# A change to a kernel

A Trainium2 kernel in raw Bass. Each change is traced through the code before it is run; then its result is given, and at the end why.

## The inputs

From the reference program:

~~~python
D_MODEL = 1024
BATCH = 1
SEQ = 1024
DEPTH = 1
CHUNK = 64
POOL_WIDTH = D_MODEL // 2
POOL_WINDOWS = (2, 4, 8, 16)
N_POOL_GROUPS = len(POOL_WINDOWS)
POOL_GROUP = POOL_WIDTH // N_POOL_GROUPS
SB_WIDTH = D_MODEL - POOL_WIDTH
SB_HEAD_DIM = 64
SB_HEADS = SB_WIDTH // SB_HEAD_DIM
Q_BLOCK = 128
D_FF = 4 * D_MODEL
PLE_DIM = 256
IN_WIDTH = POOL_WIDTH + 3 * SB_WIDTH
EPS = 1e-6
MLA_HEADS = 8
MLA_Q_RANK = 384
MLA_KV_RANK = 256
MLA_NOPE = 64
MLA_ROPE = 32
MLA_V = 64
MLA_SCALE = 1.0 / math.sqrt(MLA_NOPE + MLA_ROPE)
ROPE_THETA = 10000.0
FOX_HEADS = 8
FOX_DIM = 64
FOX_SCALE = 1.0 / math.sqrt(FOX_DIM)
D_FF_2 = 2816
CONV_WIDTH = 3
BLOCK_Q = 128
N_ADA = 6
IN_SPLITS = (
    MLA_Q_RANK,
    MLA_KV_RANK,
    MLA_ROPE,
    FOX_HEADS * FOX_DIM,
    FOX_HEADS * FOX_DIM,
    FOX_HEADS * FOX_DIM,
    FOX_HEADS,
    D_MODEL,
    D_MODEL,
)
D_IN = sum(IN_SPLITS)
IN_OFFSETS = tuple(int(v) for v in np.cumsum(IN_SPLITS)[:-1])
_drawn_inputs = setup_inputs
def setup_inputs(seed=0):
    out = dict(first_inputs(seed))
    for name, value in second_inputs(seed + 1).items():
        if name != "x":
            out[name + "_2"] = value
    return out
def setup_inputs(seed=0):
    import zlib
    import numpy as np
    out = dict(_drawn_inputs(seed))
    spreads = {}
    factors = {'g_ple': 3.617,
     'b_ada_2': 8.0,
     'norm_mix_g_2': 8.0,
     'q_norm_g_2': 8.0,
     'w_uq_2': 6.013,
     'kv_norm_g_2': 8.0,
     'b_forget_2': 2.967,
     'norm_ffn_g_2': 3.495,
     'conv_b_2': 23.165}
    for name, (base, spread) in spreads.items():
        noise = np.random.default_rng([zlib.crc32(name.encode()), seed]).standard_normal(out[name].shape)
        drawn = base * np.exp(spread * noise) if base else spread * noise
        out[name] = __import__('jax').numpy.asarray(drawn.astype(out[name].dtype))
    for name, factor in factors.items():
        out[name] = (out[name] * factor).astype(out[name].dtype)
    return out
~~~

## The kernel

This version passes the check below. Parts that the changes do not touch are left out, as marked.

~~~python
from contextlib import ExitStack
import concourse.bass as bass
from concourse import mybir
F32 = mybir.dt.float32
F32R = mybir.dt.float32r
I32 = mybir.dt.int32
ALU = mybir.AluOpType
ACT = mybir.ActivationFunctionType
AX = mybir.AxisListType.X
P = 128
S = 1024
D = 1024
KD = D // P
HALF = 512
# ... lines 15 to 21 left out
NOPE, ROPE = 64, 32
MLA_SCALE = (NOPE + ROPE) ** -0.5
# ... lines 24 to 32 left out
    at = 0
# ... lines 34 to 45 left out
    def __init__(self, sem, base=0):
        self.sem = sem
        self.base = base
    def at(self, n):
        return self.sem, self.base + n
# ... lines 51 to 56 left out
def _program(nc, ctx, wall, wada, x_t, p_t, c_row, cols1, cols2, b_ada, pos, consts, out):
# ... lines 58 to 64 left out
    def slots(name, first, n, dt=F32, shape=None):
        return nc.alloc_sbuf_tensor_at(name, shape or [P, n, S], dt, offset=MAIN + first * 4 * KB)
    def temp(name, first, n=1, dt=F32, shape=None):
        return nc.alloc_sbuf_tensor_at(name, shape or [P, n, S], dt, offset=TEMP + first * 4 * KB)
# ... lines 69 to 87 left out
    ident_f = ident[:, :].bitcast(F32)
    neg_ones_f = neg_ones[:, :].bitcast(F32)
    ps = ctx.enter_context(nc.psum_tensor("ps", [P, 8, HALF], F32))
    def pair(n):
        return ps[:, 2 * n:2 * n + 2, :].rearrange("p b n -> p (b n)")
# ... lines 93 to 105 left out
    tile_hi = F("tile_hi")
    tile_lo = F("tile_lo")
# ... lines 108 to 112 left out
    loaded = F("loaded")
    stored = F("stored")
    dve_step = F("dve_step")
# ... lines 116 to 121 left out
    c_full, a_done, ah_done, al_done, pv_done = F("c_full"), F("a_done"), F("ah_done"), F("al_done"), F("pv_done")
    o_free, q_split, v_split = F("o_free"), F("q_split"), F("v_split")
    score_full, max_done, exp_done, p_ready = F("score_full"), F("max_done"), F("exp_done"), F("p_ready")
    turn_full, forget_rows = F("turn_full"), [F("forget_rows_0"), F("forget_rows_1")]
# ... lines 126 to 129 left out
    def load_exp_ln():
        load = mybir.InstLoadActFuncSet(name=nc.get_next_instruction_name(), act_func_set_id=EXP_LN_TABLES)
        nc.scalar.add_instruction(load)
# ... lines 133 to 145 left out
    def split_weights(pool, g0, n):
        first, last = g0 + 1, min(g0 + n + 1, W_TOTAL)
        def split(b, slot, landed):
# ... lines 149 to 153 left out
            nc.gpsimd.tensor_tensor(w_lo[:, slot, :], w_raw[:, slot, :],
                                    w_hi[:, slot, :].bitcast(F32), ALU.subtract).then_inc(w_split, 1)
# ... lines 156 to 182 left out
    def dense(pe, g0, n, nk, per_block, x_hi, x_lo, ring=2, job0=0, x_flag=None, x_from=0):
        def turn(i):
            for u in range(2):
                if u == 0 and x_flag is not None:
                    pe.wait_ge(*x_flag.at(x_from + nk))
                use_block(pe, i * 2 + (g0 + u), (g0 + u) % 2, nk, per_block, x_hi, x_lo, 0,
                          i * (2 * per_block) + (job0 + u * per_block), job0 + u * per_block, ring)
# ... lines 190 to 251 left out
    def dve_apply(dve, src, k0, n, gain, lo_out, hi_out, o0, shift=None, done=0):
        def lo(k):
            dve.wait_ge(*tile_hi.at(done + k + 1))
            if shift is None:
                nc.vector.tensor_tensor(lo_out[:, o0 + k, :], tmp[:, k % 2, :],
                                        hi_out[:, o0 + k, :].bitcast(F32), ALU.subtract
                                        ).then_inc(tile_lo.sem, 1)
            else:
                nc.vector.scalar_tensor_tensor(
                    out=lo_out[:, o0 + k, :], in0=tmp[:, k % 2, :], scalar=shift(k),
                    in1=hi_out[:, o0 + k, :].bitcast(F32), op0=ALU.add, op1=ALU.subtract
                ).then_inc(tile_lo.sem, 1)
        for k in range(n):
            if k >= 2:
                dve.wait_ge(*tile_lo.at(done + k - 1))
# ... lines 267 to 272 left out
    def act_apply(act, n, hi_out, o0, shift=None, done=0):
        for k in range(n):
            act.wait_ge(*tile_tmp.at(done + k + 1))
            nc.scalar.activation(hi_out[:, o0 + k, :], tmp[:, k % 2, :], ACT.Identity,
                                 bias=0.0 if shift is None else shift(k)).then_inc(tile_hi.sem, 1)
# ... lines 278 to 292 left out
    with nc.Block() as block:
# ... lines 294 to 308 left out
        def _(pool):
# ... lines 310 to 313 left out
            nc.gpsimd.tensor_tensor(w_lo[:, 0, :], w_raw[:, 0, :], w_hi[:, 0, :].bitcast(F32),
                                    ALU.subtract).then_inc(w_split, 1)
# ... lines 316 to 323 left out
    with nc.Block() as block:
# ... lines 325 to 346 left out
        def _(dve):
# ... lines 348 to 351 left out
            def body(i):
                for u in range(2):
                    wait_tile(dve, i * 2 + (G + u), 1, 0, 0)
                    nc.vector.tensor_copy(at_tile(raw1, i * 2 + u), pair(u)).then_inc(pair_free.sem, 1)
# ... lines 356 to 371 left out
    with nc.Block() as block:
# ... lines 373 to 384 left out
        def _(act):
            for g in range(4):
# ... lines 387 to 389 left out
                nc.scalar.activation(d_hi[:, g % 2, :], dif[:, g % 2, :], ACT.Identity
                                     ).then_inc(tile_hi.sem, 1)
# ... lines 392 to 414 left out
        def _(dve):
            n = 0
            for g in range(4):
# ... lines 418 to 442 left out
                dve.wait_ge(*tile_hi.at(g + 1))
                nc.vector.tensor_tensor(d_lo[:, g % 2, :], dif[:, g % 2, :], d_hi[:, g % 2, :].bitcast(F32),
                                        ALU.subtract).then_inc(tile_lo.sem, 1)
            for g in range(4):
                dve.wait_ge(*act_step.at(2 * g + 2))
                nc.vector.tensor_tensor(y_lo[:, g, :], yp[:, 0, :], y_hi[:, g, :].bitcast(F32),
                                        ALU.subtract).then_inc(pair_free.sem, 1)
# ... lines 450 to 466 left out
    def o_copy(act, n, c):
        act.wait_ge(*o_free.at(n))
        nc.scalar.activation(o_low[:, 0:HALF], ps[HD:P, 6 + c, :], ACT.Copy).then_inc(evac.sem, 1)
    def o_add(dve, n, h, c, o_out, tile):
        dve.wait_ge(*evac.at(n + 1))
        dst = (o_out[h * HD:(h + 1) * HD, bass.ds(tile, 1), c * HALF:(c + 1) * HALF]
               .rearrange("q o n -> q (o n)"))
        nc.vector.tensor_tensor(dst, ps[0:HD, 6 + c, :], o_low[:, 0:HALF], ALU.add
                                ).then_inc(o_free.sem, 1)
    NS = 2 * len(STICK)
    with nc.Block() as block:
        def step(k):
            h, m = divmod(k, len(STICK))
            return (h, *STICK[m])
# ... lines 481 to 483 left out
        def _(act):
            load_exp_ln()
            def body(p):
                def soft(k):
# ... lines 488 to 493 left out
                    nc.scalar.activation(e_buf[:, k % 2, off:HALF], e_buf[:, k % 2, off:HALF], ACT.Ln,
                                         bias=1.0).then_inc(l_done.sem, 1)
                act.wait_ge(*pv_done.at(p * NS))
                for n, (t, s) in enumerate(((Q1, HD ** -0.5), (K1, 1.0))):
                    nc.scalar.activation(qk_hi[:, n, :], at_tile(raw1, p + t), ACT.Copy, scale=s
                                         ).then_inc(tile_hi.sem, 1)
                nc.scalar.activation(vs1[:, :, :, 0:HD], v_pair(v_tok1, p), ACT.Copy).then_inc(tile_hi.sem, 1)
                soft(0)
                for k in range(NS):
# ... lines 503 to 514 left out
                    act.wait_ge(*pv_done.at(p * NS + (k - 1)))
                    nc.scalar.activation(ah[:, k % 2, off:HALF], a_buf[:, k % 2, off:HALF], ACT.Identity
                                         ).then_inc(ah_done.sem, 1)
                    if j == 0:
                        act.wait_ge(*pv_done.at(p * NS + (k + 1)))
# ... lines 520 to 522 left out
        def _(dve):
            def body(p):
                def soft(k):
                    _, c, j, off = step(k)
                    cs = slice(off, HALF)
# ... lines 528 to 534 left out
                    nc.vector.tensor_copy(sph[:, k % 2, cs], sp_buf[:, k % 2, cs]).then_inc(sph_done.sem, 1)
# ... lines 536 to 539 left out
                for n, (t, s) in enumerate(((Q1, HD ** -0.5), (K1, 1.0))):
                    dve.wait_ge(*tile_hi.at(p * 3 + (n + 1)))
                    nc.vector.scalar_tensor_tensor(out=qk_lo[:, n, :], in0=at_tile(raw1, p + t), scalar=s,
                                                   in1=qk_hi[:, n, :].bitcast(F32), op0=ALU.mult,
                                                   op1=ALU.subtract).then_inc(q_split.sem, 1)
                dve.wait_ge(*tile_hi.at(p * 3 + 3))
# ... lines 546 to 583 left out
        def _(pe):
            def body(p):
# ... lines 586 to 612 left out
                def values(k):
                    h, c, j, off = step(k)
                    pe.wait_ge(*al_done.at(p * NS + (k + 1)))
                    f = first_of_chunk(k)
                    if f:
                        pe.wait_ge(*o_free.at(p * 4 + (2 * h + c - 1)))
                    for n, t in enumerate((ah, al)):
                        last = nc.tensor.matmul(ps[:, 6 + c, off:HALF], vs1[:, j, h, :],
                                                t[:, k % 2, off:HALF], start=f and n == 0,
                                                stop=j == 0 and n == 1, skip_group_check=True)
                    last.then_inc(pv_done.sem, 1)
# ... lines 624 to 643 left out
    def mix_squares(act, g0, n, sq0):
        for k in range(n):
            wait_tile(act, g0 + k, 1, 0, 0)
            act.wait_ge(*square_added.at(sq0 + k - 1))
            nc.scalar.activation(sq[:, k % 2, :], pair(k % 2), ACT.Square).then_inc(square_ready.sem, 1)
    def mix_evac(dve, n, dst, sq0, added0):
        for k in range(n):
# ... lines 651 to 657 left out
            nc.vector.tensor_copy(dst[:, k, :], pair(k % 2)).then_inc(pair_free.sem, 1)
    with nc.Block() as block:
# ... lines 660 to 669 left out
        def _(act):
# ... lines 671 to 676 left out
            for k in range(4):
# ... lines 678 to 685 left out
                nc.scalar.activation(y_hi[:, 4 + k, :], raw1[:, k, :], ACT.Identity).then_inc(tile_hi.sem, 1)
# ... lines 687 to 700 left out
        def _(dve):
# ... lines 702 to 708 left out
            for k in range(4):
# ... lines 710 to 715 left out
                dve.wait_ge(*tile_hi.at(k + 1))
                nc.vector.tensor_tensor(y_lo[:, 4 + k, :], raw1[:, k, :], y_hi[:, 4 + k, :].bitcast(F32),
                                        ALU.subtract).then_inc(tile_lo.sem, 1)
# ... lines 719 to 753 left out
    with nc.Block() as block:
# ... lines 755 to 790 left out
        def _(act):
# ... lines 792 to 795 left out
            def hidden(i, buf, j0, b, n):
                for t in range(2):
# ... lines 798 to 800 left out
                    nc.scalar.activation(h_hi[:, 2 * buf + t, :], tmp[:, t, :], ACT.Identity
                                         ).then_inc(tile_hi.sem, 1)
# ... lines 803 to 843 left out
        def _(dve):
# ... lines 845 to 853 left out
            def hidden(b, buf, n):
                for t in range(2):
                    wait_tile(dve, b + t, 1, 0, 0)
                    dve.wait_ge(*tile_lo.at(n + (8 + t - 1)))
                    nc.vector.tensor_scalar(tmp[:, t, :], pair(t), 0.0, None, ALU.max
                                            ).then_inc(pair_free.sem, 1)
                    dve.wait_ge(*tile_hi.at(n + (8 + t + 1)))
                    nc.vector.tensor_tensor(h_lo[:, 2 * buf + t, :], tmp[:, t, :],
                                            h_hi[:, 2 * buf + t, :].bitcast(F32), ALU.subtract
                                            ).then_inc(tile_lo.sem, 1)
            def add_down(b, full, a, m0):
                for u in range(2):
                    for m in range(4):
                        wait_tile(dve, b + u, 4, m, full + 3 * u)
                        nc.vector.tensor_tensor(acc[:, 4 * u + m, :], acc[:, 4 * u + m, :], pair(m % 2),
# ... lines 869 to 890 left out
    for f, n in ((stat_full, 2), (square_added, 8), (square_ready, 8), (mean_ready, 2), (rstd_ready, 4),
                 (residual_ready, 8), (evac, 8), (tile_tmp, 8), (tile_hi, 40), (tile_lo, 40), (dve_step, 8),
# ... lines 893 to 899 left out
    gate = temp("gate", 0, 2)
    GP, GG = W_AT["ple"], W_AT["gate"]
    with nc.Block() as block:
# ... lines 903 to 910 left out
        def _(act):
            act_squares(act, acc, 0, 8)
            act.wait_ge(*loaded.at(16))
            for k in range(2):
                nc.scalar.activation(p_hi[:, k, :], p_raw[:, k, :], ACT.Identity).then_inc(tile_hi.sem, 1)
            act_rstd(act, 1)
            for k in range(8):
                act.wait_ge(*residual_ready.at(k + 1))
                nc.scalar.activation(x_hi[:, k, :], res[:, k, :], ACT.Identity).then_inc(tile_hi.sem, 1)
            for m in range(8):
                wait_tile(act, GP + m // 4, 4, m % 4, 3 * (m // 4))
                act.wait_ge(*square_added.at(8 + m - 1))
                nc.scalar.activation(sq[:, m % 2, :], pair(m % 2), ACT.Square).then_inc(square_ready.sem, 1)
            act_rstd(act, 2)
            act.wait_ge(*square_added.at(16))
            def body(i):
                for u in range(2):
                    wait_tile(act, i * 2 + (GG + u), 1, 0, 0)
                    act.wait_ge(*evac.at(i * 2 + (8 + u - 1)))
                    nc.scalar.activation(gate[:, u, :], pair(u), ACT.Sigmoid).then_inc(act_step.sem, 1)
# ... lines 931 to 940 left out
        def _(dve):
            dve_sum_squares(dve, 8)
            for k in range(2):
                dve.wait_ge(*tile_hi.at(k + 1))
                nc.vector.tensor_tensor(p_lo[:, k, :], p_raw[:, k, :], p_hi[:, k, :].bitcast(F32),
                                        ALU.subtract).then_inc(tile_lo.sem, 1)
            dve_mean(dve, 1, -1.0 / D)
            dve.wait_ge(*rstd_ready.at(2))
            for k in range(8):
# ... lines 950 to 955 left out
                if k:
                    dve.wait_ge(*tile_hi.at(2 + k))
                    nc.vector.tensor_tensor(x_lo[:, k - 1, :], res[:, k - 1, :],
                                            x_hi[:, k - 1, :].bitcast(F32), ALU.subtract
                                            ).then_inc(tile_lo.sem, 1)
            dve.wait_ge(*tile_hi.at(10))
            nc.vector.tensor_tensor(x_lo[:, 7, :], res[:, 7, :], x_hi[:, 7, :].bitcast(F32), ALU.subtract
# ... lines 963 to 966 left out
            for k in range(8):
# ... lines 968 to 975 left out
                dve.wait_ge(*tile_hi.at(2 + k + 1))
                nc.vector.tensor_tensor(res[:, k, :], res[:, k, :], emb[:, k, :], ALU.add
                                        ).then_inc(pair_free.sem, 1)
    for f, n in ((loaded, 16), (square_ready, 16), (square_added, 16), (stat_full, 2), (mean_ready, 2),
                 (rstd_ready, 4), (tile_hi, 10), (tile_lo, 10), (tile_full, 6), (residual_ready, 8),
                 (evac, 16), (act_step, 8), (dve_step, 8), (pair_free, 16)):
        f.close(n)
    raw2 = slots("in2_raw", 22, 18)
# ... lines 984 to 994 left out
    with nc.Block() as block:
# ... lines 996 to 1004 left out
        def _(act):
# ... lines 1006 to 1009 left out
            def body(i):
                for u in range(2):
                    wait_tile(act, i * 2 + (G + 18 + u), 1, 0, 0)
                    act.wait_ge(*gate_stored[u].at(i * 16))
                    nc.scalar.activation(gate_out[:, u, :], pair(u), ACT.Sigmoid).then_inc(pair_free.sem, 1)
# ... lines 1015 to 1024 left out
        def _(dve):
# ... lines 1026 to 1033 left out
            def body(i):
                for u in range(2):
                    wait_tile(dve, i * 2 + (G + u), 1, 0, 0)
                    nc.vector.tensor_copy(at_tile(raw2, i * 2 + u), pair(u)).then_inc(pair_free.sem, 1)
            turns(dve, 9, body)
    for f, n in ((loaded, 16), (stored, 16), (gate_stored[0], 128), (gate_stored[1], 128), (square_ready, 8), (square_added, 8), (stat_full, 1),
                 (mean_ready, 1), (rstd_ready, 2), (tile_tmp, 8), (tile_hi, 8), (tile_lo, 8),
                 (dve_step, 1), (pair_free, 34)):
# ... lines 1042 to 1048 stand in the diff
    def nmax(n):
        return stat[:, 4 * (n % 2):4 * (n % 2) + 1]
    def psum_p(n):
        return stat[:, 4 * (n % 2) + 1:4 * (n % 2) + 2]
    def prsum(n):
        return stat[:, 4 * (n % 2) + 2:4 * (n % 2) + 3]
    def pmax(n):
        return stat[:, 4 * (n % 2) + 3:4 * (n % 2) + 4]
    def turned(q, n):
# ... lines 1058 to 1093 stand in the diff
            def body(p):
                def scores(n):
                    i, h = n % 8, n // 8
# ... lines 1097 to 1103 stand in the diff
                        ops = operands(h)
                        for q, (a, b) in enumerate(ops):
                            last = nc.tensor.matmul(dst, a[:, i * P:(i + 1) * P], b[:, ks], start=q == 0,
                                                    stop=q == len(ops) - 1)
                            if q == 0 and c == i // 4:
                                nc.tensor.matmul(dst[:, (i % 4) * P:(i % 4 + 1) * P], ident[:, :],
                                                 mask[:, :], start=False, stop=False, skip_group_check=True)
                    last.then_inc(score_full.sem, 1)
                def turn(n):
                    pe.wait_ge(*p_ready.at(p * STEPS + (n + 1)))
                    for q, (m, g) in enumerate(GROUPS):
                        if m == n:
# ... lines 1116 to 1141 stand in the diff
        def _(dve):
            def body(p):
                steps = [0]
                def top(n):
                    w = (n % 8 + 1) * P
                    dve.wait_ge(*score_full.at(p * STEPS + (n + 1)))
                    nc.vector.tensor_reduce(pmax(n), pair(n % 2)[:, 0:w], AX, ALU.max
                                            ).then_inc(dve_step.sem, 1)
                    steps[0] += 1
# ... lines 1151 to 1181 stand in the diff
        for f, n in ((max_done, STEPS), (exp_done, STEPS), (score_full, STEPS), (p_ready, STEPS),
                     (dve_step, 2 * STEPS), (turn_full, NG), (tile_hi, NG), (tile_lo, NG), (pv_done, 4),
                     (evac, 4), (o_free, 4)):
            f.close(4 * n)
    v_tok2 = slots("v_tokens_2", 16, 4, F32, [P, 8, HALF])
    fr = slice(HD, HD + 8)
# ... lines 1188 to 1195 stand in the diff
        def _(sp):
            sp.dma_start(mask_in[:, :], consts[:, 5 * P:6 * P]).then_inc(loaded.sem, 16)
        @block.scalar
        def _(act):
            act.wait_ge(*dve_step.at(2))
            nc.scalar.activation(f_l[fr, 0, :], f_x[fr, 0, :], ACT.Abs).then_inc(act_step.sem, 1)
            act.wait_ge(*act_step.at(1))
            nc.scalar.activation(f_l[fr, 0, :], f_l[fr, 0, :], ACT.Exp, scale=-1.0).then_inc(act_step.sem, 1)
            act.wait_ge(*act_step.at(2))
            nc.scalar.activation(f_l[fr, 0, :], f_l[fr, 0, :], ACT.Ln, bias=1.0).then_inc(act_step.sem, 1)
        @block.tensor
        def _(pe):
            for m in range(4):
                if m >= 2:
                    pe.wait_ge(*evac.at(m - 1))
                for b in range(8):
                    last = nc.tensor.transpose(ps[:, 2 * (m % 2) + b // 4, (b % 4) * P:(b % 4 + 1) * P],
                                               raw2[:, FV + m, b * P:(b + 1) * P], ident_f)
                last.then_inc(turn_full.sem, 1)
        @block.vector
        def _(dve):
            n = 0
            def step(ins):
                nonlocal n
                ins.then_inc(dve_step.sem, 1)
                n += 1
                return n
            step(nc.vector.memset(f_one[fr, 0, :], 1.0))
            dve.wait_ge(*dve_step.at(step(nc.vector.tensor_scalar(
                f_x[fr, 0, :], raw2[fr, KRF, :], cols[fr, COLS2["b_forget"]:COLS2["b_forget"] + 1], None,
                ALU.add))))
            step(nc.vector.memset(fs[:, :].bitcast(F32), 1.0))
            step(nc.vector.memset(fm[:, :].bitcast(F32), 1.0))
            dve.wait_ge(*loaded.at(16))
            step(nc.vector.tensor_copy(mask[:, :], mask_in[:, :]))
            for m in range(4):
                dve.wait_ge(*turn_full.at(m + 1))
                nc.vector.tensor_copy(v_tok2[:, :, m * P:(m + 1) * P],
                                      pair(m % 2).rearrange("p (b n) -> p b n", n=P)
                                      ).then_inc(evac.sem, 1)
            dve.wait_ge(*act_step.at(3))
            dve.wait_ge(*dve_step.at(step(nc.vector.scalar_tensor_tensor(
                out=f_x[fr, 0, :], in0=f_x[fr, 0, :], scalar=0.0, in1=f_l[fr, 0, :], op0=ALU.min,
                op1=ALU.subtract))))
            dve.wait_ge(*dve_step.at(step(nc.vector.tensor_tensor_scan(
                out=f_cum[fr, 0, :], data0=f_one[fr, 0, :], data1=f_x[fr, 0, :], initial=0.0, op0=ALU.mult,
                op1=ALU.add))))
            dve.wait_ge(*dve_step.at(step(nc.vector.tensor_copy(f_rows[fr, 0, :], f_cum[fr, 0, :]))))
            dve.wait_ge(*dve_step.at(step(nc.vector.tensor_tensor(
                f_rows[fr, 1, :], f_cum[fr, 0, :], f_rows[fr, 0, :].bitcast(F32), ALU.subtract))))
            for q in range(2):
                step(nc.vector.tensor_scalar(f_rows[fr, 2 + q, :], f_rows[fr, q, :].bitcast(F32), -1.0, None,
                                             ALU.mult))
            counted.append(n)
    for f, n in ((loaded, 16), (act_step, 3), (turn_full, 4), (evac, 4), (dve_step, counted.pop())):
# ... lines 1251 to 1253 left out
    vs2 = slots("fox_v_split", 20, 2, F32R, [P, 8, 2, P])
    with nc.Block() as block:
        @block.sync
        def _(sp):
            def body(p):
                for h in range(2):
                    if p:
                        sp.wait_ge(*score_full.at(p * STEPS + (8 * h - 8)))
                    r, row = 32 * h, p * 2 + (HD + h)
                    for dst, at, src in ((fs, 2, 0), (fs, 3, 1), (fm, 0, 2), (fm, 1, 3)):
# ... lines 1264 to 1267 left out
        def act_split(act, p, h):
            if h == 0:
                act.wait_ge(*pv_done.at(p * 4))
                for n, (t, sc) in enumerate(((FQ, HD ** -0.5), (FK, 1.0))):
                    nc.scalar.activation(f_hi[:, n, :], at_tile(raw2, p + t), ACT.Copy, scale=sc
                                         ).then_inc(act_step.sem, 1)
                nc.scalar.activation(vs2[:, :, :, 0:HD], v_pair(v_tok2, p), ACT.Copy
                                     ).then_inc(act_step.sem, 1)
        def dve_split(dve, p, h):
            if h == 0:
                for n, (t, sc) in enumerate(((FQ, HD ** -0.5), (FK, 1.0))):
                    dve.wait_ge(*act_step.at(p * 3 + (n + 1)))
                    nc.vector.scalar_tensor_tensor(out=f_lo[:, n, :], in0=at_tile(raw2, p + t), scalar=sc,
                                                   in1=f_hi[:, n, :].bitcast(F32), op0=ALU.mult,
                                                   op1=ALU.subtract).then_inc(q_split.sem, 1)
                dve.wait_ge(*act_step.at(p * 3 + 3))
                nc.vector.tensor_tensor(vs2[:, :, :, HD:P], v_pair(v_tok2, p),
                                        vs2[:, :, :, 0:HD].bitcast(F32), ALU.subtract
                                        ).then_inc(v_split.sem, 1)
        def pe_ready(pe, p, h):
            pe.wait_ge(*q_split.at(p * 2 + 2))
            pe.wait_ge(*v_split.at(p + 1))
            pe.wait_ge(*forget_rows[h].at(p * 64 + 64))
        def operands(h):
# ... lines 1292 to 1298 stand in the diff
        f.close(n)
    cx_hi = slots("latent_hi", 0, 5, F32R)
    cx_lo = slots("latent_lo", 5, 5, F32R)
    qm = slots("mla_q", 32, 8)
    km = slots("mla_k", 16, 4)
    vt = slots("mla_v", 10, 4)
    v_tok3 = slots("v_tokens_3", 20, 4, F32, [P, 8, HALF])
    rope_cos = slots("rope_cos", 14, 1)
    rope_sin = slots("rope_sin", 15, 1)
    pos_in = temp("positions", 0, 1, I32)
    r_a, r_b, r_c = temp("rope_a", 0, 1), temp("rope_b", 1, 1), temp("rope_c", 4, 1)
# ... lines 1310 to 1313 left out
    with nc.Block() as block:
# ... lines 1315 to 1324 left out
        def _(dve):
            n = 0
            dve.wait_ge(*loaded.at(16))
            def step(ins):
                nonlocal n
                ins.then_inc(dve_step.sem, 1)
                n += 1
                dve.wait_ge(*dve_step.at(n))
            V = nc.vector
            step(V.tensor_copy(r_b[:, 0, :], pos_in[:, 0, :]))
            step(V.tensor_scalar(r_b[:, 0, :], r_b[:, 0, :], C2("inv_freq", 0), None, ALU.mult))
            for q, (dst, turn) in enumerate(((rope_sin, 0.0), (rope_cos, 0.25))):
                step(V.tensor_scalar(r_c[:, 0, :], r_b[:, 0, :], 1.0 / TWO_PI, turn, ALU.mult, ALU.add))
                step(V.tensor_scalar(r_c[:, 0, :], r_c[:, 0, :], ROUND, None, ALU.add))
                step(V.tensor_scalar(r_c[:, 0, :], r_c[:, 0, :], ROUND, None, ALU.subtract))
                for i, part in enumerate(PI_PARTS):
                    step(V.scalar_tensor_tensor(out=dst[:, 0, :], in0=r_c[:, 0, :], scalar=-part,
                                                in1=(dst if i else r_b)[:, 0, :], op0=ALU.mult, op1=ALU.add))
                step(V.tensor_scalar(dst[:, 0, :], dst[:, 0, :], turn * TWO_PI, 3.141592, ALU.add, ALU.min))
                step(V.tensor_scalar(dst[:, 0, :], dst[:, 0, :], -3.141592, None, ALU.max))
# ... lines 1345 to 1348 left out
    with nc.Block() as block:
# ... lines 1350 to 1356 left out
        def _(act):
            act_squares(act, raw2, CQ, 3)
# ... lines 1359 to 1361 left out
            for k in range(2):
                nc.scalar.activation(sq[:, k, :], raw2[:, CKV + k, :], ACT.Square).then_inc(square_ready.sem, 1)
            act_rstd(act, 2)
            act_apply(act, 2, cx_hi, 3, done=3)
            for h in range(8):
                wait_tile(act, GQ + h // 2, 2, h % 2, h // 2)
                nc.scalar.activation(qm[0:HD, h, :], pair(h % 2)[0:HD, :], ACT.Copy).then_inc(act_step.sem, 1)
        @block.tensor
        def _(pe):
# ... lines 1371 to 1376 left out
            for m in range(4):
                pe.wait_ge(*pair_free.at(16 + m - 1))
                for b in range(8):
                    last = nc.tensor.transpose(ps[:, 2 * (m % 2) + b // 4, (b % 4) * P:(b % 4 + 1) * P],
                                               vt[:, m, b * P:(b + 1) * P], ident_f)
                last.then_inc(turn_full.sem, 1)
        @block.vector
        def _(dve):
# ... lines 1385 to 1387 left out
            dve_apply(dve, raw2, CQ, 3, lambda k: C2("q_norm", k), cx_lo, cx_hi, 0)
# ... lines 1389 to 1391 left out
            dve_apply(dve, raw2, CKV, 2, lambda k: C2("kv_norm", k), cx_lo, cx_hi, 3, done=3)
            rows, swap = slice(HD, HD + ROPE), slice(HD + ROPE, P)
            dve.wait_ge(*tile_lo.at(5))
            for h in range(8):
                wait_tile(dve, GQ + h // 2, 2, h % 2, h // 2)
                nc.vector.tensor_tensor(qm[rows, h, :], pair(h % 2)[rows, :], rope_cos[rows, 0, :], ALU.mult
# ... lines 1398 to 1401 left out
                nc.vector.tensor_tensor(r_a[rows, 0, :], pair(h % 2)[swap, :], rope_sin[swap, 0, :], ALU.mult
# ... lines 1403 to 1405 left out
                nc.vector.tensor_tensor(qm[rows, h, :], qm[rows, h, :], r_a[rows, 0, :], ALU.add
                                        ).then_inc(dve_step.sem, 1)
            for u in range(2):
                for m in range(4):
                    wait_tile(dve, GK + u, 4, m, 4 + 3 * u)
                    nc.vector.tensor_copy((km, vt)[u][:, m, :], pair(m % 2)).then_inc(pair_free.sem, 1)
            for m in range(4):
                dve.wait_ge(*turn_full.at(m + 1))
                nc.vector.tensor_copy(v_tok3[:, :, m * P:(m + 1) * P],
                                      pair(m % 2).rearrange("p (b n) -> p b n", n=P)
                                      ).then_inc(pair_free.sem, 1)
    for f, n in ((square_ready, 5), (square_added, 5), (stat_full, 2), (mean_ready, 2), (rstd_ready, 4),
                 (tile_tmp, 5), (tile_hi, 5), (tile_lo, 5), (act_step, 8), (dve_step, 16), (turn_full, 4),
# ... lines 1419 to 1423 left out
    k_in = temp("mla_k_in", 0, 1)
    r_k = temp("rope_k", 1, 1)
    vs3 = slots("mla_v_split", 28 - 4, 2, F32R, [P, 8, 2, P])
    E_ROWS = slice(0, NOPE + ROPE)
    with nc.Block() as block:
# ... lines 1429 to 1434 left out
        def _(dve):
            rows = slice(HD, HD + ROPE)
            nc.vector.tensor_tensor(r_k[rows, 0, :], raw2[0:ROPE, KRF, :], rope_cos[0:ROPE, 0, :], ALU.mult
                                    ).then_inc(dve_step.sem, 1)
            nc.vector.tensor_tensor(k_in[rows, 0, :], raw2[ROPE:2 * ROPE, KRF, :], rope_sin[ROPE:2 * ROPE, 0, :],
# ... lines 1440 to 1444 left out
            nc.vector.tensor_tensor(m_kl[rows, 0, :], r_k[rows, 0, :], m_kh[rows, 0, :].bitcast(F32),
                                    ALU.subtract).then_inc(dve_step.sem, 1)
    act_step.close(1)
    dve_step.close(4)
    with nc.Block() as block:
        def act_split3(act, p, h):
            act.wait_ge(*score_full.at(p * STEPS + 8 * h))
            act.wait_ge(*q_split.at(p * 4 + 2 * h))
            nc.scalar.activation(k_in[0:HD, 0, :], at_tile(km[h * HD:(h + 1) * HD, :, :], p), ACT.Copy
                                 ).then_inc(act_step.sem, 1)
            nc.scalar.activation(m_qh[E_ROWS, 0, :], at_tile(qm[E_ROWS, :, :], p * 2 + h), ACT.Copy
                                 ).then_inc(act_step.sem, 1)
            act.wait_ge(*act_step.at(p * 7 + (3 * h + (1 if h == 0 else 2))))
            nc.scalar.activation(m_kh[0:HD, 0, :], k_in[0:HD, 0, :], ACT.Copy).then_inc(act_step.sem, 1)
            if h == 0:
                act.wait_ge(*pv_done.at(p * 4))
                nc.scalar.activation(vs3[:, :, :, 0:HD], v_pair(v_tok3, p), ACT.Copy
                                     ).then_inc(act_step.sem, 1)
        def dve_split3(dve, p, h):
            base = 4 * h
            dve.wait_ge(*act_step.at(p * 7 + (base + 2)))
            nc.vector.tensor_tensor(m_ql[E_ROWS, 0, :], at_tile(qm[E_ROWS, :, :], p * 2 + h),
                                    m_qh[E_ROWS, 0, :].bitcast(F32), ALU.subtract).then_inc(q_split.sem, 1)
            dve.wait_ge(*act_step.at(p * 7 + (base + 3)))
            nc.vector.tensor_tensor(m_kl[0:HD, 0, :], k_in[0:HD, 0, :], m_kh[0:HD, 0, :].bitcast(F32),
                                    ALU.subtract).then_inc(q_split.sem, 1)
            if h == 0:
                dve.wait_ge(*act_step.at(p * 7 + 4))
                nc.vector.tensor_tensor(vs3[:, :, :, HD:P], v_pair(v_tok3, p),
                                        vs3[:, :, :, 0:HD].bitcast(F32), ALU.subtract
                                        ).then_inc(v_split.sem, 1)
        def pe_ready3(pe, p, h):
            pe.wait_ge(*q_split.at(p * 4 + (2 * h + 2)))
            pe.wait_ge(*v_split.at(p + 1))
# ... lines 1479 to 1485 stand in the diff
        f.close(n)
    om_hi, om_lo = slots("o_mla_hi", 0, 4, F32R), slots("o_mla_lo", 4, 4, F32R)
    of_hi, of_lo = slots("o_fox_hi", 8, 4, F32R), slots("o_fox_lo", 12, 4, F32R)
    y2_hi, y2_lo = slots("y2_hi", 16, 8, F32R), slots("y2_lo", 24, 8, F32R)
    g_in = slots("gate_in", 32, 8)
    y_t = temp("gated", 0, 4)
    G = W_AT["o2"]
    def load_gates(eng, i):
# ... lines 1494 to 1497 left out
    with nc.Block() as block:
# ... lines 1499 to 1508 left out
        def _(act):
            for k in range(4):
                nc.scalar.activation(om_hi[:, k, :], qm[:, 2 * k, :], ACT.Identity).then_inc(tile_hi.sem, 1)
            for k in range(4):
                nc.scalar.activation(of_hi[:, k, :], raw2[:, FQ + k, :], ACT.Identity).then_inc(tile_hi.sem, 1)
            for m in range(8):
                act.wait_ge(*tile_tmp.at(m + 1))
                nc.scalar.activation(y2_hi[:, m, :], y_t[:, m % 2, :], ACT.Identity).then_inc(tile_hi.sem, 1)
# ... lines 1517 to 1519 left out
        def _(pe):
            pe.wait_ge(*tile_lo.at(8))
            for i in range(4):
                for q, (a, b) in enumerate(((om_hi, om_lo), (of_hi, of_lo))):
                    use_block(pe, G + 2 * i + q, (G + q) % 2, 4, 2, a, b, 0, 4 * i + 2 * q, 2 * q, 4)
        @block.vector
        def _(dve):
            for k in range(8):
                dve.wait_ge(*tile_hi.at(k + 1))
                src, hi, lo = ((qm[:, 2 * k, :], om_hi, om_lo) if k < 4 else
                               (raw2[:, FQ + k - 4, :], of_hi, of_lo))
                nc.vector.tensor_tensor(lo[:, k % 4, :], src, hi[:, k % 4, :].bitcast(F32), ALU.subtract
                                        ).then_inc(tile_lo.sem, 1)
            for i in range(4):
                for q in range(2):
                    for m in range(2):
# ... lines 1536 to 1539 left out
                        nc.vector.tensor_tensor(y_t[:, 2 * q + m, :], pair(2 * q + m),
                                                g_in[:, 4 * (i % 2) + 2 * q + m, :], ALU.mult
                                                ).then_inc(pair_free.sem, 1)
                for m in range(2):
# ... lines 1544 to 1546 left out
                    dve.wait_ge(*tile_hi.at(8 + 2 * i + m + 1))
                    nc.vector.tensor_tensor(y2_lo[:, 2 * i + m, :], y_t[:, m, :],
                                            y2_hi[:, 2 * i + m, :].bitcast(F32), ALU.subtract
                                            ).then_inc(tile_lo.sem, 1)
    for f, n in ((gates_in[0], 64), (gates_in[1], 64), (tile_hi, 16), (tile_lo, 16), (tile_tmp, 8), (tile_full, 8), (pair_free, 16)):
# ... lines 1552 to 1555 left out
    with nc.Block() as block:
# ... lines 1557 to 1568 left out
        def _(dve):
            for k in range(8):
                wait_tile(dve, G + k, 1, 0, 0)
                nc.vector.tensor_copy(mix2[:, k, :], pair(k % 2)).then_inc(pair_free.sem, 1)
# ... lines 1573 to 1612 left out
    for f, n in ((residual_ready, 8), (square_ready, 8), (square_added, 8), (stat_full, 1), (mean_ready, 1),
                 (rstd_ready, 2), (tile_tmp, 8), (tile_hi, 8), (tile_lo, 8), (dve_step, 1), (evac, 8)):
        f.close(n)
    conv_y = temp("conv_out", 0, 3)
    with nc.Block() as block:
# ... lines 1618 to 1644 left out
        def _(act):
            def hidden(b, buf, tile0, n):
                for t in range(2):
                    for half in range(2):
                        wait_tile(act, b + 2 * t + half, 1, 0, 0)
                        act.wait_ge(*tile_lo.at(n + t))
                        nc.scalar.activation(conv_y[:, half, :], pair(half), ACT.Identity,
                                             scale=at_col(tile0 + (t + conv_col("conv2", half, 0))),
                                             bias=at_col(tile0 + (t + conv_col("conv_b", half, 0)))
# ... lines 1654 to 1657 left out
                    nc.scalar.activation(h2_hi[:, 2 * buf + t, :], conv_y[:, 1, :], ACT.Identity
                                         ).then_inc(tile_hi.sem, 1)
# ... lines 1660 to 1677 left out
        def _(dve):
            def hidden(b, buf, tile0, n):
                for t in range(2):
                    for half in range(2):
                        dve.wait_ge(*evac.at(n * 2 + (2 * t + half + 1)))
                        y, z = conv_y[:, half, :], pair(half)
                        nc.vector.scalar_tensor_tensor(
                            out=y[:, 1:S], in0=z[:, 0:S - 1],
                            scalar=at_col(tile0 + (t + conv_col("conv1", half, 0))), in1=y[:, 1:S],
                            op0=ALU.mult, op1=ALU.add).then_inc(dve_step.sem, 1)
                        dve.wait_ge(*pair_free_up(n, t, half))
                        nc.vector.scalar_tensor_tensor(
                            out=y[:, 2:S], in0=z[:, 0:S - 2],
                            scalar=at_col(tile0 + (t + conv_col("conv0", half, 0))), in1=y[:, 2:S],
# ... lines 1692 to 1696 left out
                    dve.wait_ge(*tile_hi.at(n + (t + 1)))
                    nc.vector.tensor_tensor(h2_lo[:, 2 * buf + t, :], conv_y[:, 1, :],
                                            h2_hi[:, 2 * buf + t, :].bitcast(F32), ALU.subtract
                                            ).then_inc(tile_lo.sem, 1)
            def down(i, n):
                b = i * 12 + (G + 8 + 6 * n) if not isinstance(i, int) else G + 64
                for u in range(2):
                    for m in range(4):
                        wait_tile(dve, b + u, 4, m, i * 12 + (6 * n + 3 * u))
                        nc.vector.tensor_tensor(acc2[:, 4 * u + m, :], acc2[:, 4 * u + m, :], pair(m % 2),
# ... lines 1707 to 1795 left out
    om, of = strips(a["w_o_mla_2"][0]), strips(a["w_o_fox_2"][0])
# ... lines 1797 to 1838 left out
~~~

## The check

Each version is built for the chip and then run in the instruction-level simulator with its race detector on. The run must end, and the outputs must be finite and agree with the reference within bounds. A version can fail by a data race, a semaphore race, a deadlock, NaN or inf, wrong values, a read of memory that it has not written, or a refusal by the build. The simulator fills memory that was never written with NaN and refuses most reads of bytes that still belong to an earlier tile.

## Change 1, to the kernel above

~~~diff
--- before.py
+++ after.py
@@ -1042,7 +1042,8 @@
         f.close(n)
     pt_hi = slots("p_turned_hi", 0, 4, F32R, [P, 8, HALF])
     pt_lo = slots("p_turned_lo", 4, 4, F32R, [P, 8, HALF])
-    prob = slots("prob", 8, 2)
+    pt0_hi = slots("p_turned_0_hi", 8, 2, F32R, [P, 4, HALF])
+    pt0_lo = slots("p_turned_0_lo", 14, 2, F32R, [P, 4, HALF])
     STEPS = 16
     GROUPS = [(n, g) for n in range(STEPS) for g in range((n % 8) // 4 + 1)]
     NG = len(GROUPS)
@@ -1058,36 +1059,44 @@
         return ps[:, 4 + q % 2, 0:n * P].rearrange("q (a b) -> q a b", b=P)
     def first_group(n):
         return sum(1 for m, _ in GROUPS if m < n)
-    def softmax_attention(block, scale, vs, act_split, dve_split, pe_ready, operands, o_out, o_tile,
+    def softmax_attention(block, scale, prob, vs, act_split, dve_split, pe_ready, operands, o_out, o_tile,
                           pe_extra=None, pool_part=None):
+        def turned_out(n):
+            return (pt0_hi, pt0_lo) if n % 8 < 4 else (pt_hi, pt_lo)
+        def output_due(n):
+            return (n - 6) // 4 if n >= 6 and (n - 6) % 4 == 0 else None
         @block.scalar
         def _(act):
             def body(p):
                 def exp(n):
                     w = (n % 8 + 1) * P
                     act.wait_ge(*max_done.at(p * STEPS + (n + 1)))
-                    act.wait_ge(*turn_full.at(p * NG + first_group(n - 1)))
-                    nc.scalar.activation(prob[:, n % 2, 0:w], pair(n % 2)[:, 0:w], ACT.Exp, bias=nmax(n),
+                    act.wait_ge(*turn_full.at(p * NG + (first_group(n - 2) if n >= 3 else 0)))
+                    nc.scalar.activation(prob[:, n % 3, 0:w], pair(n % 2)[:, 0:w], ACT.Exp, bias=nmax(n),
                                          scale=scale, accum_out=psum_p(n)).then_inc(exp_done.sem, 1)
+                def hi(n):
+                    act.wait_ge(*pv_done.at(p * 4 + (n // 4 - 1)))
+                    for q, (m, g) in enumerate(GROUPS):
+                        if m == n:
+                            a, b = 4 * g, min(4 * g + 4, n % 8 + 1)
+                            act.wait_ge(*turn_full.at(p * NG + (q + 1)))
+                            nc.scalar.activation(turned_out(n)[0][:, a:b, (n % 4) * P:(n % 4 + 1) * P],
+                                                 turned(q, b - a), ACT.Copy).then_inc(tile_hi.sem, 1)
+                def output(k):
+                    act.wait_ge(*pv_done.at(p * 4 + (k + 1)))
+                    o_copy(act, p * 4 + k, k % 2)
                 act_split(act, p, 0)
                 exp(0)
-                for n in range(STEPS):
+                for n in range(STEPS + 1):
                     if n + 1 < STEPS:
                         if n + 1 == 8:
                             act_split(act, p, 1)
                         exp(n + 1)
-                    if n % 4 == 0 and n:
-                        act.wait_ge(*pv_done.at(p * 4 + n // 4))
-                        o_copy(act, p * 4 + (n // 4 - 1), (n // 4 - 1) % 2)
-                    for q, (m, g) in enumerate(GROUPS):
-                        if m == n:
-                            a, b = 4 * g, min(4 * g + 4, n % 8 + 1)
-                            act.wait_ge(*turn_full.at(p * NG + (q + 1)))
-                            act.wait_ge(*pv_done.at(p * 4 + n // 4))
-                            nc.scalar.activation(pt_hi[:, a:b, (n % 4) * P:(n % 4 + 1) * P],
-                                                 turned(q, b - a), ACT.Copy).then_inc(tile_hi.sem, 1)
-                act.wait_ge(*pv_done.at(p * 4 + 4))
-                o_copy(act, p * 4 + 3, 1)
+                    if n:
+                        hi(n - 1)
+                    if output_due(n) is not None:
+                        output(output_due(n))
+                output(3)
             turns(act, 4, body)
         @block.tensor
         def _(pe):
@@ -1097,7 +1106,7 @@
                     if i == 0:
                         pe_ready(pe, p, h)
                     w = (i + 1) * P
-                    pe.wait_ge(*p_ready.at(p * STEPS + (n - 1)))
+                    pe.wait_ge(*exp_done.at(p * STEPS + (n - 1)))
                     for c in range((w + HALF - 1) // HALF):
                         ks = slice(c * HALF, min(w, (c + 1) * HALF))
                         dst = ps[:, 2 * (n % 2) + c, 0:ks.stop - ks.start]
@@ -1116,26 +1125,27 @@
                             pe.wait_ge(*tile_lo.at(p * NG + (q - 1)))
                             for t in range(4 * g, min(4 * g + 4, n % 8 + 1)):
                                 last = nc.tensor.transpose(ps[:, 4 + q % 2, (t % 4) * P:(t % 4 + 1) * P],
-                                                           prob[:, n % 2, t * P:(t + 1) * P], ident_f)
+                                                           prob[:, n % 3, t * P:(t + 1) * P], ident_f)
                             last.then_inc(turn_full.sem, 1)
                 def values(k):
                     h, c = divmod(k, 2)
-                    done = first_group(4 * k + 4)
-                    pe.wait_ge(*tile_lo.at(p * NG + done))
+                    hi, lo = turned_out(4 * k)
+                    pe.wait_ge(*tile_lo.at(p * NG + first_group(4 * k + 4)))
                     pe.wait_ge(*o_free.at(p * 4 + (k - 1)))
-                    order = [(0, pt_hi)] + [(j, t) for j in range(1, 4 * c + 4) for t in (pt_hi, pt_lo)]
-                    for q, (j, t) in enumerate(order + [(0, pt_lo)]):
+                    order = [(0, hi)] + [(j, t) for j in range(1, 4 * c + 4) for t in (hi, lo)]
+                    for q, (j, t) in enumerate(order + [(0, lo)]):
                         off = max(0, j - 4 * c) * P
                         last = nc.tensor.matmul(ps[:, 6 + c, off:HALF], vs[:, j, h, :], t[:, j, off:HALF],
                                                 start=q == 0, stop=q == len(order), skip_group_check=True)
                     last.then_inc(pv_done.sem, 1)
                 scores(0)
-                for n in range(STEPS):
+                for n in range(STEPS + 1):
                     if n + 1 < STEPS:
                         scores(n + 1)
-                    if n % 4 == 0 and n:
-                        values(n // 4 - 1)
-                    turn(n)
+                    if n:
+                        turn(n - 1)
+                    if n >= 5 and (n - 5) % 4 == 0:
+                        values((n - 5) // 4)
                 values(3)
             turns(pe, 4, body)
         @block.vector
@@ -1151,31 +1161,38 @@
                     dve.wait_ge(*dve_step.at(p * (2 * STEPS) + steps[0]))
                     nc.vector.tensor_scalar(nmax(n), pmax(n), -scale, None, ALU.mult
                                             ).then_inc(max_done.sem, 1)
-                dve_split(dve, p, 0)
-                top(0)
-                for n in range(STEPS):
-                    if n + 1 < STEPS:
-                        if n + 1 == 8:
-                            dve_split(dve, p, 1)
-                        top(n + 1)
+                def normalise(n):
                     w = (n % 8 + 1) * P
                     dve.wait_ge(*exp_done.at(p * STEPS + (n + 1)))
                     nc.vector.reciprocal(prsum(n), psum_p(n)).then_inc(dve_step.sem, 1)
                     steps[0] += 1
                     dve.wait_ge(*dve_step.at(p * (2 * STEPS) + steps[0]))
-                    nc.vector.tensor_scalar(prob[:, n % 2, 0:w], prob[:, n % 2, 0:w], prsum(n), None,
+                    nc.vector.tensor_scalar(prob[:, n % 3, 0:w], prob[:, n % 3, 0:w], prsum(n), None,
                                             ALU.mult).then_inc(p_ready.sem, 1)
-                    if n % 4 == 0 and n:
-                        k = n // 4 - 1
-                        o_add(dve, p * 4 + k, k // 2, k % 2, o_out, o_tile(p))
+                def lo(n):
+                    hi, low = turned_out(n)
                     for q, (m, g) in enumerate(GROUPS):
                         if m == n:
                             a, b = 4 * g, min(4 * g + 4, n % 8 + 1)
                             dve.wait_ge(*tile_hi.at(p * NG + (q + 1)))
                             cs = slice((n % 4) * P, (n % 4 + 1) * P)
-                            nc.vector.tensor_tensor(pt_lo[:, a:b, cs], turned(q, b - a),
-                                                    pt_hi[:, a:b, cs].bitcast(F32), ALU.subtract
+                            nc.vector.tensor_tensor(low[:, a:b, cs], turned(q, b - a),
+                                                    hi[:, a:b, cs].bitcast(F32), ALU.subtract
                                                     ).then_inc(tile_lo.sem, 1)
+                dve_split(dve, p, 0)
+                top(0)
+                for n in range(STEPS + 1):
+                    if n + 1 < STEPS:
+                        if n + 1 == 8:
+                            dve_split(dve, p, 1)
+                        top(n + 1)
+                    if n < STEPS:
+                        normalise(n)
+                    if n:
+                        lo(n - 1)
+                    if output_due(n) is not None:
+                        k = output_due(n)
+                        o_add(dve, p * 4 + k, k // 2, k % 2, o_out, o_tile(p))
                 o_add(dve, p * 4 + 3, 1, 1, o_out, o_tile(p))
             turns(dve, 4, body)
     def close_attention():
@@ -1188,8 +1205,8 @@
     f_x, f_l, f_cum = (slots(n, k, 1) for n, k in (("forget_x", 0), ("forget_l", 1), ("forget_cum", 2)))
     f_one = slots("forget_ones", 3, 1)
     f_rows = temp("forget_rows", 1, 4, F32R)
-    fs = slots("forget_stationary", 14, 1, F32R, [P, S])
-    fm = slots("forget_moving", 15, 1, F32R, [P, S])
+    fs = temp("forget_stationary", 0, 1, F32R, [P, S])
+    fm = slots("forget_moving", 36, 1, F32R, [P, S])
     mask_in = temp("mask_in", 0, 1, F32, [P, P])
     with nc.Block() as block:
         @block.sync
@@ -1292,7 +1309,7 @@
             r, f = slice(HD * h, HD * h + HD), slice(32 * h, 32 * h + 4)
             return ((f_hi[r, 0, :], f_hi[r, 1, :]), (f_hi[r, 0, :], f_lo[r, 1, :]),
                     (f_lo[r, 0, :], f_hi[r, 1, :]), (fs[f, :], fm[f, :]))
-        softmax_attention(block, 1.0, vs2, act_split, dve_split, pe_ready, operands, raw2,
+        softmax_attention(block, 1.0, slots("prob_fox", 37, 3), vs2, act_split, dve_split, pe_ready, operands, raw2,
                           lambda p: p + FQ)
     close_attention()
     for f, n in ((act_step, 12), (q_split, 8), (v_split, 4), (forget_rows[0], 256), (forget_rows[1], 256)):
@@ -1479,7 +1496,7 @@
         def operands3(h):
             return tuple((a[E_ROWS, 0, :], b[E_ROWS, 0, :])
                          for a, b in ((m_qh, m_kh), (m_qh, m_kl), (m_ql, m_kh)))
-        softmax_attention(block, MLA_SCALE, vs3, act_split3, dve_split3, pe_ready3, operands3, qm,
+        softmax_attention(block, MLA_SCALE, temp("prob_mla", 1, 3), vs3, act_split3, dve_split3, pe_ready3, operands3, qm,
                           lambda p: p * 2)
     close_attention()
     for f, n in ((act_step, 28), (q_split, 16), (v_split, 4)):
~~~

### Trace

1. Hunks in order.
- `prob` at slots 8-9 goes. `pt0_hi` takes slots 8-9 and `pt0_lo` takes slots 14-15, both [P, 4, HALF] F32R.
- `softmax_attention` takes `prob` as an argument. ACT gains `hi`, `output` and `output_due`, its loop runs `STEPS + 1` trips, and `prob` rotates over three slots.
- PE: `scores` waits on `exp_done` instead of `p_ready`, `turn` reads `n % 3`, `values` picks its buffer by `turned_out(4 * k)`, and `turn` and `values` come later.
- DVE: `normalise` and `lo` become functions, with `lo` one trip later.
- `fs` moves from slot 14 to TEMP offset 0, and `fm` moves from slot 15 to slot 36. Both are touched in the forget block and in the fox block.
- The fox `prob` is slots 37-39. The MLA `prob` is TEMP 1-3.

2. Does the score pipeline deadlock or lose a hazard? PE trip n=0 runs `scores(1)`, whose wait is `exp_done` at `n - 1` = 0. Trip 1 runs `scores(2)` with `exp_done` at 1, so exp(0) has finished with pair 0 before step 2 overwrites it. `top(0)` read the same banks earlier, and `max_done` orders it before exp(0). On trip 1, `turn(0)` needs `p_ready` 1, which `normalise(0)` gave on DVE trip 0. ACT trip 1 runs exp(2), which needs `max_done` 3, and that comes from `top(2)` after `scores(2)`. Nothing waits backwards.

3. Is a `prob` slot overwritten before its transpose? exp(3) writes slot 0, last read by `turn(0)`, and waits `turn_full` at `first_group(1)` = 1, which is that turn. In the middle, exp(9) writes slot 0 last held by step 6, and `first_group(7)` counts every group with m ≤ 6. exp(0) of the next p waits `p * NG`, all groups of the previous p. The three-slot rotation closes.

4. Are the statistics reused too early? exp(n+1) writes `psum_p` in the slot of step n-1. It waits for `max_done` from `top(n+1)`. DVE reaches that only after `normalise(n-1)`, whose reciprocal was awaited through `dve_step`. `nmax(n-1)` is rewritten after `score_full` n+2, itself behind `exp_done` n. Both are ordered.

5. Are the turned buffers safe? Steps 0-3 and 8-11 use `pt0_*` with i of 0..3, so `b` is at most 4 and the [P, 4, HALF] shape holds. Steps 4-7 and 12-15 use `pt_*`. `hi(8)` waits `pv_done` at `8 // 4 - 1` = 1, that is values(0), the last reader of `pt0`. `values(0)` comes at PE trip 5 and waits `tile_lo` at `first_group(4)` = 4, filled by `lo(3)` on DVE trip 4. Output 0 falls on trip 6, output 2 on trip 14, and output 3 after the loop, while `values(3)` follows the last `turn(15)`. ACT trip 5's `hi(4)` waits `pv_done` 0, so no cycle arises. `values(1)` waits `o_free` at 0, while `values(2)`, which rewrites bank 6, waits `o_free` at 1. Counts per p stay 4 for `pv_done` and NG for `tile_hi`, matching the closes.

6. Slots 14-15 in the MLA part: `rope_cos` and `rope_sin` live there, and the last printed reads are in the block of `r_k`, before the MLA attention block. The fox attention precedes their writing. These two uses do not overlap in time on the printed lines.

7. TEMP offset 0 in the forget block. The new line is `fs = temp("forget_stationary", 0, 1, F32R, [P, S])`, so it covers bytes TEMP+0 to TEMP+4095 per partition. Two lines below, unchanged, stands `mask_in = temp("mask_in", 0, 1, F32, [P, P])`, which covers TEMP+0 to TEMP+511. `temp` places by `offset=TEMP + first * 4 * KB` for both, so the first 512 bytes of every partition are shared. Do the two live in the same block?

8. They do. SP issues `sp.dma_start(mask_in[:, :], consts[:, 5 * P:6 * P]).then_inc(loaded.sem, 16)` with nothing printed before it in its stream. DVE issues `step(nc.vector.memset(fs[:, :].bitcast(F32), 1.0))` after a wait only on its own `dve_step` 2. The wait `dve.wait_ge(*loaded.at(16))` stands after both memsets. So a DMA write and a VectorE write hit the same 512 bytes with no order between them. The Trainium skill (DMA: Bandwidth & Descriptors) names the completion semaphore as the order a DMA gives, and the memset does not wait for it. Before the change `fs` was slot 14, away from TEMP, so the missing wait was harmless. This is a write-write race on every schedule.

9. Its values could also be wrong either way. If the memset lands last, `tensor_copy(mask[:, :], mask_in[:, :])` copies ones into the causal mask. If the DMA lands last, `fs` begins with 128 columns of mask data in place of ones in the rows not refilled by the forget-row DMAs.

10. Slot 36 for `fm`. `raw2 = slots("in2_raw", 22, 18)` spans slots 22-39, so `fm` is tile 14 of `raw2`. The column tile constants are left out. CQ, CKV and KRF are read after the fox attention, FQ holds its output, and FK is read in `act_split`, so a placement of `fm` and `prob_fox` that keeps those alive leaves the FV tiles for 36-39. If that is the layout, `memset(fm ...)` overwrites `raw2[:, FV, :]` while PE runs `nc.tensor.transpose(..., raw2[:, FV + m, b * P:(b + 1) * P], ident_f)` from the block's start. No wait joins the two: DVE waits `turn_full` only after the memsets. That would be a second race, engine against engine. It depends on the unseen FV.

11. The fox `prob` at slots 37-39 is first written in the next block, so the transposes of the forget block are over by then. MLA `prob` at TEMP 1-3 overlaps `r_k`, which was last used in an earlier block; `k_in` at TEMP 0 lies apart. The placement of `m_qh` and its siblings is left out and is not guessed at. Operand kinds are unchanged: F32 `prob` with `ident_f` for transposes, F32R split operands for `values`.

12. Weighing. The reordered attention pipeline holds in every wait that was traced. The move of `fs` onto `mask_in` is certain from printed lines: two unordered writes to the same bytes in one block, met ahead of either call of `softmax_attention`. The `fm` overlap with FV is a likely second race of the same kind. The race detector should stop at this block before wrong values reach an output, so a data race is forecast.

Verdict before the run: it fails with a data race (chance of passing: 3 in 100).

### Result

The version failed with a data race.

~~~text
RaceCondition: Single-core race (core 0)
WRITE(forget_stationary_5257) without proper synchronization with prior op WRITE(mask_in_5259) that updates loaded to 196, but this WRITE only waited on loaded >= 180. The prior op is SDMA packets on HWDGE queue of SP (qSPDynamicHW) engines 0,1,2,3,4,5,6,7,8,9,10,11,12,13,14,15 (#196 on engine 0).
Prior Instruction I-5263 :  SP DMACopy out=[dt.float32@mask_in_5259_set:[[128, 128], [1, 128]]] in=[dt.float32@consts_set+640:[[784, 128], [1, 128]]] queue=qSPDynamicHW mode=Copy oob_is_err=True cce_op=AluOpType.bypass single_packet=False ant_dge_precooked=True  update:S[loaded]+=16
Current Instruction I-5313 : DVE Memset wait:S[dve_step]>=56 out=[dt.float32@forget_stationary_5257_set:[[1024, 128], [1, 1024]]] mode=Const constant=1065353216  update:S[dve_step]++1
~~~

## Trying a fix

Step 8 found this fault. The WRITE of `forget_stationary_5257` is the `fs` memset (I-5313), which has waited only for `loaded` >= 180; the `mask_in_5259` DMA (I-5263) takes it to 196. Step 10's likely overlap of `fm` with FV is mended too.

~~~diff
--- before.py
+++ after.py
@@ -1242,8 +1242,7 @@
                 f_x[fr, 0, :], raw2[fr, KRF, :], cols[fr, COLS2["b_forget"]:COLS2["b_forget"] + 1], None,
                 ALU.add))))
+            dve.wait_ge(*loaded.at(16))
+            dve.wait_ge(*dve_step.at(step(nc.vector.tensor_copy(mask[:, :], mask_in[:, :]))))
             step(nc.vector.memset(fs[:, :].bitcast(F32), 1.0))
-            step(nc.vector.memset(fm[:, :].bitcast(F32), 1.0))
-            dve.wait_ge(*loaded.at(16))
-            step(nc.vector.tensor_copy(mask[:, :], mask_in[:, :]))
             for m in range(4):
                 dve.wait_ge(*turn_full.at(m + 1))
@@ -1251,4 +1250,5 @@
                                       pair(m % 2).rearrange("p (b n) -> p b n", n=P)
                                       ).then_inc(evac.sem, 1)
+            step(nc.vector.memset(fm[:, :].bitcast(F32), 1.0))
             dve.wait_ge(*act_step.at(3))
             dve.wait_ge(*dve_step.at(step(nc.vector.scalar_tensor_tensor(
~~~

The `fs` memset now follows the DMA's completion and the awaited copy into `mask`, so it neither races nor spoils the mask. The `fm` memset follows `turn_full` 4, after every FV transpose. `dve_step` keeps its total, `act` still finds `f_x` at step 2, and no wait points backwards. What remains is the placement of unseen tensors such as `m_qh` and `f_hi` against the new `prob` and `pt0` slots; the traced attention waits hold, so a pass is likely. Chance of passing: 84 in 100.

The patched version passed the check.

The run confirms that the patch closes the reported race; the patched version was not run on a chip. It cures the fault: the memset of `fs` follows both the DMA into `mask_in` and the copy out of it. The two buffers still share their first 512 bytes, but no longer at the same time. Placing `mask_in` on bytes free in this block would be another mend. Moving the `fm` memset rests on a guess at the left-out FV, and no run tested it alone.

## Why change 1 failed

Two buffers placed by fixed offset on the same bytes need an order between their uses: the memset of `fs` must come after the DMA has landed and after the copy into `mask` has read it. The rule comes from the code's offsets and the message; the DMA page adds that only the full completion increment means landed data. Before the change, slot 14 kept `fs` off these bytes. A chip would be exposed as well.

The trace in hindsight. Steps 7 and 8 decided it, and both hold. Step 5's less obvious counts hold as well: a `pv_done` count of 1 means that `values(0)` has finished.

Step 10 rested on the left-out FV constant, and no run settles it: the first stopped at the `fs` memset, and the patched version moves the `fm` memset behind the four `turn_full` waits, so it lacks that suspected fault. Step 11 left the placement of `m_qh` open; the patched version keeps the change's slots and passed, so the check found no fault there.

To carry over. When a change moves a buffer to a new fixed offset, list every other buffer that covers any of its bytes and may still be in use, in the same block or across blocks. Then check that the buffer used second is first written only after every write to the shared bytes for the first one, a DMA included, has landed, and after the last read of them.
